# A change to a kernel

A Trainium2 kernel in raw Bass. Each change is traced through the code before it is run; then its result is given, and at the end why.

## The inputs

From the reference program:

~~~python
D_MODEL = 1024
BATCH = 1
SEQ = 256
DEPTH = 1
N_META = 16
CHUNK = 128
PAD = CHUNK - N_META
CONF_WIDTH = D_MODEL
CONF_KERNEL = 31
SSM_INNER = 2 * D_MODEL
SSM_HEAD_DIM = 64
SSM_HEADS = SSM_INNER // SSM_HEAD_DIM
SSM_GROUPS = 4
SSM_STATE = 128
SSM_CONV = 7
XBC_WIDTH = SSM_INNER + 2 * SSM_GROUPS * SSM_STATE
N_BRANCHES = 2
N_EXPERTS = 16
CAPACITY_FACTOR = 2
EXPERT_FF = 2 * D_MODEL
OFF_CONF = 0
OFF_Z = OFF_CONF + 2 * CONF_WIDTH
OFF_XBC = OFF_Z + SSM_INNER
OFF_DT = OFF_XBC + XBC_WIDTH
OFF_GATE = OFF_DT + 2 * SSM_HEADS
IN_WIDTH = OFF_GATE + N_BRANCHES * D_MODEL
EPS = 1e-6
GLA_HEADS = 4
GLA_DK = 64
GLA_DV = 128
GLA_GATE_RANK = 16
GLA_GATE_TEMP = 16.0
GLA_CHUNK = 64
SWA_HEADS = 8
SWA_KV_HEADS = 2
SWA_HEAD_DIM = 64
SWA_WINDOW = 128
SWA_BLOCK = 128
PEER_HEADS = 8
PEER_N_KEYS = 128
PEER_N_EXPERTS = PEER_N_KEYS * PEER_N_KEYS
PEER_QUERY_DIM = 256
PEER_TOPK = 16
PEER_TOKEN_BLOCK = 128
RMS_EPS = 1e-6
GLA_QK_WIDTH = GLA_HEADS * GLA_DK
def setup_inputs(seed=0):
    out = dict(first_inputs(seed))
    for name, value in second_inputs(seed + 1).items():
        if name != "x":
            out[name + "_2"] = value
    return out
def setup_inputs(seed=0):
    import zlib
    import numpy as np
    out = dict(_drawn_inputs(seed))
    spreads = {}
    factors = {'b_conf_dw': 3.736,
     'conf_ln_g': 6.147,
     'conf_ln_b': 6.094,
     'b_ssm_conv': 3.054,
     'ssm_d': 6.537,
     'w_ssm_norm': 4.605,
     'w_norm_ffn': 3.852,
     'norm1_g_2': 7.273,
     'norm2_g_2': 64.0,
     'b_gla_alpha_2': 8.0,
     'gla_norm_g_2': 24.645,
     'swa_sinks_2': 40.28,
     'swa_norm_g_2': 64.0,
     'final_g_2': 8.111}
    for name, (base, spread) in spreads.items():
        noise = np.random.default_rng([zlib.crc32(name.encode()), seed]).standard_normal(out[name].shape)
        drawn = base * np.exp(spread * noise) if base else spread * noise
        out[name] = __import__('jax').numpy.asarray(drawn.astype(out[name].dtype))
    for name, factor in factors.items():
        out[name] = (out[name] * factor).astype(out[name].dtype)
    return out
~~~

## The kernel

This version passes the check below. Parts that the changes do not touch are left out, as marked.

~~~python
from contextlib import ExitStack
import concourse.bass as bass
from concourse import mybir
P = 128
F32 = mybir.dt.float32
F32R = mybir.dt.float32r
U32 = mybir.dt.uint32
ACT = mybir.ActivationFunctionType
ALU = mybir.AluOpType
AX_X = mybir.AxisListType.X
D = 1024
KT = D // P
SEQ = 256
# ... lines 14 to 167 left out
def in_projection(nc, s):
    w = s.w
    BANKS = 4
# ... lines 171 to 204 left out
    with nc.Block() as block:
# ... lines 206 to 209 left out
        def _(pe):
            for i, (kind, m, unit, c) in enumerate(tiles):
                for at, ready, src, bank, done in ((SUM_AT, conf_done, s.conf, 4, summed), (VAR_AT, squared, squares, 5, var)):
                    if (kind, m) == at:
# ... lines 214 to 218 left out
                if i >= BANKS:
                    pe.wait_ge(evacuated, i - BANKS + 1)
                bank = s.ps[:, i % BANKS, :]
# ... lines 222 to 232 left out
        def _(act):
# ... lines 234 to 237 left out
            for i, (kind, m, unit, c) in enumerate(tiles):
# ... lines 239 to 251 left out
                src = s.ps[:, i % BANKS, 0:T]
                if kind == "a":
                    ins = act.activation(s.cpad[:, m, CONF_PAD:CONF_PAD + T], src, ACT.Copy)
# ... lines 255 to 258 left out
                elif kind == "x":
                    ins = act.activation(s.xpad[:, m, SSM_PAD:SSM_PAD + T], src, ACT.Copy)
# ... lines 261 to 266 left out
                else:
                    for j, (t0, n) in enumerate(TT):
                        ins = act.activation(s.dt_raw[0:n, j, :], s.ps[0:n, i % BANKS, j * 64:j * 64 + 64], ACT.Copy)
# ... lines 270 to 326 left out
SCANS = (FWD, BWD)
SCAN_COLS = [sum(n for _, n, _ in scan) for scan in SCANS]
DECAYS = 4
def ssd_prepare(nc, s):
# ... lines 331 to 353 left out
    with nc.Block() as block:
        @block.vector
        def _(dve):
# ... lines 357 to 365 left out
            for g in range(GROUPS):
                dve.wait_ge(cb, 3 * (g + 1))
                for j, (t0, n) in enumerate(TT):
                    for scan, mask, off in ((FWD, s.upto, 0), (BWD, s.since, SCAN_COLS[0])):
                        c0, width, at = scan[j]
                        last = dve.tensor_tensor(s.cb[0:n, g, off + at:off + at + width],
# ... lines 372 to 378 left out
        def _(act):
            for j, (t0, n) in enumerate(TT):
                for q in range(IT // 4):
                    i = 4 * j + q
                    act.wait_ge(xt, i + 1)
                    act.activation(s.x_tok[0:n, j, 512 * q:512 * q + 512], s.ps[0:n, 5 + i % 3, :], ACT.Copy)\
# ... lines 385 to 415 left out
def ssd_scan(nc, s):
# ... lines 417 to 451 left out
    with nc.Block() as block:
# ... lines 453 to 456 left out
        def _(pe):
# ... lines 458 to 465 left out
            for i in range(PASSES):
                h, d = i // 2, i % 2
                for r, at in enumerate(ADA_PASSES):
                    if i in at:
                        ada_products(pe, r, at.index(i))
# ... lines 471 to 478 left out
                for j, (t0, n) in enumerate(TT):
                    c0, width, at = SCANS[d][j]
                    last = pe.matmul(out[:, c0:c0 + width], xd(i)[0:n, j, :], s.decays[i % DECAYS][0:n, at:at + width],
# ... lines 482 to 487 left out
        def _(act):
            def scale_x(i):
# ... lines 490 to 492 left out
                for j, (t0, n) in enumerate(TT):
                    last = act.activation(xd(i)[0:n, j, :], s.x_tok[0:n, j, 64 * h:64 * h + 64], ACT.Copy,
# ... lines 495 to 498 left out
            for i in range(PASSES):
                h, d = i // 2, i % 2
                if i in (at.stop + 3 for at in ADA_PASSES):
                    r = i // 22
                    act.wait_ge(ada_done, r + 1)
                    for j in range(4):
                        act.activation(s.modrow[32 * j:32 * j + 1, r, :], s.ps[32 * j:32 * j + 1, 6 + r % 2, :],
                                       ACT.Copy).then_inc(ada_row, 1)
# ... lines 507 to 524 left out
        def _(dve):
# ... lines 526 to 531 left out
            def exponents(i):
# ... lines 533 to 536 left out
                for j, (t0, n) in enumerate(TT):
                    c0, width, at = SCANS[d][j]
                    dve.tensor_scalar(s.decays[i % DECAYS][0:n, at:at + width], s.ps[0:n, i % ROWS, c0:c0 + width],
# ... lines 540 to 554 left out
def project(nc, s, name, units, tiles, src, n, evacuate):
    BANKS = 8
# ... lines 557 to 560 left out
    with nc.Block() as block:
# ... lines 562 to 565 left out
        def _(pe):
            for i, (unit, c, width) in enumerate(tiles):
                wt = s.w.wait(pe, unit)
                if i >= BANKS:
                    pe.wait_ge(out, i - BANKS + 1)
                for k in range(kt):
                    last = pe.matmul(s.ps[0:width, i % BANKS, 0:n], wt[:, k, c:c + width], src[:, k, :],
# ... lines 573 to 575 left out
        def _(dve):
            for i, (_, _, width) in enumerate(tiles):
                dve.wait_ge(tiled, i + 1)
                evacuate(dve, i, s.ps[0:width, i % BANKS, 0:n]).then_inc(out, 1)
# ... lines 580 to 598 left out
def route(nc, s):
# ... lines 600 to 605 left out
    with nc.Block() as block:
# ... lines 607 to 611 left out
        def _(pe):
# ... lines 613 to 645 left out
            for half in range(2):
                for m in range(KT):
                    i = KT * half + m
                    if i >= 3:
                        pe.wait_ge(gathered_out, i - 2)
                    for j, (t0, n) in enumerate(TT):
                        for part in (s.tok_hi, s.tok_lo):
                            last = pe.matmul(s.ps[:, 5 + i % 3, 0:SLOTS // 2], part[0:n, j, P * m:P * m + P],
                                             s.onehot[0:n, j, SLOTS // 2 * half:SLOTS // 2 * (half + 1)],
# ... lines 655 to 657 left out
        def _(act):
            for j, (t0, n) in enumerate(TT):
                for q in range(2):
                    i = 2 * j + q
                    act.wait_ge(tok, i + 1)
                    act.activation(s.tok_hi[0:n, j, 512 * q:512 * q + 512], s.ps[0:n, 5 + i % 3, :], ACT.Copy)\
# ... lines 664 to 666 left out
            for half in range(2):
                for m in range(KT):
                    i = KT * half + m
                    act.wait_ge(gathered, i + 1)
                    act.activation(s.picked[:, m, SLOTS // 2 * half:SLOTS // 2 * (half + 1)],
                                   s.ps[:, 5 + i % 3, 0:SLOTS // 2], ACT.Copy).then_inc(gathered_out, 1)
            act.wait_ge(gathered_out, 2 * KT)
        @block.vector
        def _(dve):
# ... lines 676 to 697 left out
            for r in range(ROUNDS):
                at = slice(8 * r, 8 * r + 8)
                link(dve.max(s.top[:, at], s.work[:, :]))
                link(dve.max_index(s.top_at[:, at], s.top[:, at], s.work[:, :]))
                if r + 1 < ROUNDS:
                    link(dve.match_replace(s.work[:, :], s.top[:, at], s.work[:, :], -1.0))
# ... lines 704 to 710 left out
            for j in range(3):
                for half in range(2):
                    last = dve.tensor_scalar(s.onehot[:, j, SLOTS // 2 * half:SLOTS // 2 * (half + 1)],
                                             s.ps[:, 3 + half, 0:SLOTS // 2], s.row[:, j:j + 1], None, ALU.is_equal)
# ... lines 715 to 730 left out
def experts(nc, s):
# ... lines 732 to 743 left out
    with nc.Block() as block:
# ... lines 745 to 764 left out
        def _(pe):
            for sem in (products, turned, down, scattered):
                pe.sem_inc(sem, FIRST)
            with pe.Fori(0, EXPERTS) as e:
# ... lines 769 to 777 left out
                for c in range(2):
# ... lines 779 to 784 left out
                    for j in range(2):
                        wd = arrived(pe, e, 8 + 2 * c + j).rearrange("p (q n) -> p q n", q=4)
                        for q in range(4):
                            for half in range(2):
                                last = pe.matmul(s.ps[HALF * half:HALF * half + CAP, 5, :],
                                                 s.hidden_t[:, c, q, HALF * j:HALF * j + CAP],
                                                 wd[:, q, 512 * half:512 * half + 512],
# ... lines 792 to 801 left out
        def _(act):
            with act.Fori(0, EXPERTS) as e:
# ... lines 804 to 809 left out
                act.activation(s.y[:, :], s.ps[0:PAIR, 5, :], ACT.Copy).then_inc(y_out, 1)
# ... lines 811 to 837 left out
QT = SEQ // P
SWA_HEADS = 8
def by_tokens(nc, s):
# ... lines 841 to 844 left out
    with nc.Block() as block:
# ... lines 846 to 849 left out
        def _(pe):
# ... lines 851 to 855 left out
            for j in range(QT):
# ... lines 857 to 862 left out
        def _(act):
            for j in range(QT):
                act.wait_ge(done, 2 * j + 1)
                act.activation(s.v_gla[:, j, :], s.ps[:, 2 * j, :], ACT.Copy)
                act.wait_ge(done, 2 * j + 2)
                act.activation(s.v_swa[:, j, :], s.ps[:, 2 * j + 1, 0:P], ACT.Copy).then_inc(out, 1)
            act.activation(s.r_gla[:, :, :], s.r_gla[:, :, :], ACT.Silu)
            act.wait_ge(out, QT)
# ... lines 871 to 879 left out
def linear_attention(nc, s):
    cum, names = s.cum, ("refs", "q_in", "q_exp", "q_out", "k_in", "k_exp", "k_out", "scores", "masked", "o", "o_copied",
                         "squared", "summed", "std", "done")
    refs, q_in, q_exp, q_out, k_in, k_exp, k_out, scores, masked, o_done, o_out, squared, summed, std, done = (
        s.sem(f"gla_{k}") for k in names)
    tiles = [(b, j) for b in range(GLA_BLOCKS) for j in range(QT) if GLA_BLOCK * (b + 1) > P * j]
    with nc.Block() as block:
        @block.vector
        def _(dve):
# ... lines 889 to 918 left out
            for h in range(GLA_HEADS):
                dve.wait_ge(scores, h + 1)
                dve.tensor_tensor(s.sc_gla[:, h, :, :], s.ps[:, h, :].rearrange("p (j t) -> p j t", j=QT),
# ... lines 922 to 931 left out
        def _(pool):
            pool.memset(s.causal[:, :, :], 1.0).then_inc(done, 1)
            pool.wait_ge(done, 1)
            pool.affine_select(out=s.causal[:, :, :], in_=s.causal[:, :, :], compare_op=ALU.is_ge, fill=0.0,
                               base=0, pattern=[[-P, QT], [1, SEQ]], channel_multiplier=-1).then_inc(done, 1)
        @block.scalar
        def _(act):
# ... lines 939 to 943 left out
            for h in range(GLA_HEADS):
                act.wait_ge(o_done, h + 1)
                act.activation(s.sq_gla[:, SEQ * h:SEQ * h + SEQ], s.ps[:, 4 + h % 2, 0:SEQ], ACT.Square).then_inc(squared, 1)
                act.activation(s.cat[:, h, :], s.ps[:, 4 + h % 2, 0:SEQ], ACT.Copy).then_inc(o_out, 1)
# ... lines 948 to 951 left out
        def _(pe):
            pe.wait_ge(refs, 1)
            pe.wait_ge(q_out, 1)
            for h in range(GLA_HEADS):
# ... lines 956 to 964 left out
                last.then_inc(scores, 1)
            for h in range(GLA_HEADS):
# ... lines 967 to 969 left out
                for j in range(QT):
                    last = pe.matmul(s.ps[:, 4 + h % 2, 0:SEQ], s.v_gla[:, j, GLA_DV * h:GLA_DV * h + GLA_DV],
                                     s.sc_gla[:, h, j, :], start=j == 0, stop=j == QT - 1)
# ... lines 973 to 977 left out
def window_attention(nc, s):
    PARTS = ((0, P, P), (P, 2 * P, 0))
    names = ("consts", "far", "scores", "maxed", "exp", "normed", "turned", "copied", "o", "o_out", "shift")
    consts, far, scores, maxed, exped, normed, turned, copied, o_done, o_out, shift = (s.sem(f"swa_{k}") for k in names)
    W = 3 * P
    with nc.Block() as block:
# ... lines 984 to 989 left out
                               base=P, pattern=[[-1, 2 * P]], channel_multiplier=1).then_inc(consts, 1)
            pool.wait_ge(consts, 2)
            pool.affine_select(out=s.dist[:, :], in_=s.dist[:, :], compare_op=ALU.is_ge, fill=-NEG,
                               base=-1, pattern=[[1, 2 * P]], channel_multiplier=-1).then_inc(far, 1)
        @block.tensor
        def _(pe):
            for h in range(SWA_HEADS):
                r, m = 64 * (h // 4), h % 4
                pe.matmul(s.ps[:, h, 0:P], s.q_swa[r:r + 64, m, 0:P], s.k_swa[r:r + 64, 0:P], start=True, stop=True)
                pe.matmul(s.ps[:, h, P:W], s.q_swa[r:r + 64, m, P:SEQ], s.k_swa[r:r + 64, 0:SEQ],
                          start=True, stop=True).then_inc(scores, 1)
            def turn(h):
                pe.wait_ge(normed, h + 1)
                if h >= 2:
                    pe.wait_ge(copied, h - 1)
                for q in range(3):
                    last = pe.matmul(s.ps[:, h % 2, P * q:P * q + P], s.sc_swa[:, h, P * q:P * q + P], s.ident[:, :],
                                     is_transpose=True, start=True, stop=True)
                last.then_inc(turned, 1)
            turn(0)
            for h in range(SWA_HEADS):
                r, m = 64 * (h // 4), h % 4
                if h + 1 < SWA_HEADS:
                    turn(h + 1)
                pe.wait_ge(copied, h + 1)
                out, v = s.ps[r:r + 64, 4 + m, :], s.v_swa
                pe.matmul(out[:, 0:P], v[:, 0, r:r + 64], s.p_t[:, h % 2, 0:P], start=True, stop=True)
                pe.matmul(out[:, P:SEQ], v[:, 0, r:r + 64], s.p_t[:, h % 2, P:2 * P], start=True, stop=False)
                pe.matmul(out[:, P:SEQ], v[:, 1, r:r + 64], s.p_t[:, h % 2, 2 * P:W], start=False, stop=True)\
                  .then_inc(o_done, 1)
        @block.vector
        def _(dve):
            link = lambda ins: s.dve.link(dve, ins)
            dve.wait_ge(far, 1)
            for h in range(SWA_HEADS):
                dve.wait_ge(scores, h + 1)
                for c, n, c0 in PARTS:
                    last = dve.scalar_tensor_tensor(s.sc_swa[:, h, c:c + n], s.dist[:, c0:2 * P],
                                                    -(2.0 ** -(h + 1)), s.ps[:, h, c:c + n], ALU.mult, ALU.add)
            link(last)
            for q, (c, n, _) in enumerate(PARTS):
                last = dve.tensor_reduce(s.max_swa[:, q, :], s.sc_swa[:, :, c:c + n], AX_X, ALU.max)
            link(last)
            for q in range(2):
                last = dve.tensor_tensor(s.max_swa[:, q, :], s.max_swa[:, q, :], s.col("sinks"), ALU.max)
            link(last)
            for q in range(2):
                last = dve.tensor_tensor(s.sink[:, q, :], s.col("sinks"), s.max_swa[:, q, :], ALU.subtract)
            link(last)
            dve.tensor_scalar(s.max_swa[:, :, :], s.max_swa[:, :, :], -1.0, None, ALU.mult).then_inc(maxed, 1)
            dve.wait_ge(exped, 1)
            link(dve.tensor_tensor(s.sum_swa[:, :, :], s.sum_swa[:, :, :], s.sink[:, :, :], ALU.add))
            link(dve.reciprocal(s.sum_swa[:, :, :], s.sum_swa[:, :, :]))
            for h in range(SWA_HEADS):
                for q, (c, n, _) in enumerate(PARTS):
                    last = dve.tensor_scalar(s.sc_swa[:, h, c:c + n], s.sc_swa[:, h, c:c + n],
                                             s.sum_swa[:, q, h:h + 1], None, ALU.mult)
                last.then_inc(normed, 1)
            for m in range(4):
                dve.wait_ge(o_done, m + 5)
                last = dve.tensor_copy(s.cat[:, 4 + m, :], s.ps[:, 4 + m, 0:SEQ])
            link(last)
        @block.scalar
        def _(act):
            act.wait_ge(maxed, 1)
            act.activation(s.sink[:, :, :], s.sink[:, :, :], ACT.Exp)
            for h in range(SWA_HEADS):
                for q, (c, n, _) in enumerate(PARTS):
                    last = act.activation(s.sc_swa[:, h, c:c + n], s.sc_swa[:, h, c:c + n], ACT.Exp,
                                          bias=s.max_swa[:, q, h:h + 1], accum_out=s.sum_swa[:, q, h:h + 1])
            last.then_inc(exped, 1)
            for h in range(SWA_HEADS):
                act.wait_ge(turned, h + 1)
                if h >= 2:
                    act.wait_ge(o_done, h - 1)
                act.activation(s.p_t[:, h % 2, :], s.ps[:, h % 2, 0:W], ACT.Copy).then_inc(copied, 1)
KEYS = 128
PEER_HEADS = 8
TOPK = 16
LISTS = PEER_HEADS * TOPK
# ... lines 1070 to 1091 stand in the diff
                wt = w.wait(pe, u_q + m // 4)
                if m >= BANKS:
                    pe.wait_ge(query_out, m - BANKS + 1)
                for k in range(KT):
                    last = pe.matmul(s.ps[:, m % BANKS, 0:SEQ], wt[:, k, P * (m % 4):P * (m % 4) + P], s.m2[:, k, :],
                                     start=k == 0, stop=k == KT - 1)
                last.then_inc(query, 1)
                if m:
                    score(m - 1)
            score(QUERIES - 1)
            for b in range(BATCHES):
                pe.wait_ge(lists, b + 1)
                for j in range(QT):
                    for q in range(3):
                        last = pe.matmul(s.ps[HALF * b:HALF * b + HALF, j, P * q:P * q + P],
                                         s.lists[:, b, q, HALF * j:HALF * j + HALF], s.ident[:, :],
                                         start=True, stop=True)
# ... lines 1109 to 1131 stand in the diff
                rows = slice(HALF * b, HALF * b + HALF)
                for j in range(QT):
                    act.activation(s.lists_t[rows, :, P * j:P * j + P],
                                   s.ps[rows, j, 0:3 * P].rearrange("p (q t) -> p q t", q=3), ACT.Copy).then_inc(turned_out, 1)
            act.wait_ge(turned_out, BATCHES * QT)
        @block.vector
        def _(dve):
            link = link_of(dve)
            def top16(values, best, where):
                n = len(values)
                for i in range(n):
                    last = dve.max(best[i][:, 0:8], values[i])
                link(last)
                for i in range(n):
                    last = dve.max_index(where[i][:, 0:8], best[i][:, 0:8], values[i])
                link(last)
                for i in range(n):
                    last = dve.match_replace(values[i], best[i][:, 0:8], values[i], -3.0e38)
                link(last)
                for i in range(n):
                    last = dve.max(best[i][:, 8:16], values[i])
                link(last)
# ... lines 1154 to 1168 stand in the diff
                link(dve.tensor_tensor(s.cand[:, :, :, :], v1.unsqueeze(3).to_broadcast(shape),
                                       v2.unsqueeze(2).to_broadcast(shape), ALU.add))
                flat = s.cand[:, :, :, :].rearrange("p h a b -> p h (a b)")
                gate = s.lists[:, b, 2, :].rearrange("p (h k) -> p h k", h=PEER_HEADS)
                top16([flat[:, h, :] for h in range(PEER_HEADS)], [gate[:, h, :] for h in range(PEER_HEADS)],
                      [s.pair[:, h, :] for h in range(PEER_HEADS)])
                dve.tensor_scalar(s.half_i[:, 0, :, :], s.pair[:, :, :], 4, None, ALU.logical_shift_right)
                link(dve.tensor_scalar(s.half_i[:, 1, :, :], s.pair[:, :, :], TOPK - 1, None, ALU.bitwise_and))
                link(dve.tensor_copy(s.half_f[:, :, :, :], s.half_i[:, :, :, :]))
                link(dve.tensor_copy(s.first[:, :], gate[:, :, 0:1].rearrange("p h o -> p (h o)")))
                dve.tensor_tensor(gate, gate, s.first[:, :].unsqueeze(2).to_broadcast([P, PEER_HEADS, TOPK]), ALU.subtract)\
                   .then_inc(shifted, 1)
                for q in range(2):
                    hit = s.cand[:, :, :, :]
                    link(dve.tensor_tensor(hit.rearrange("p h k a -> p (h k) a"),
                                           s.half_f[:, q, :, :].rearrange("p h k -> p (h k)").unsqueeze(2).to_broadcast([P, LISTS, TOPK]),
                                           s.iota[:, 0:TOPK].unsqueeze(1).to_broadcast([P, LISTS, TOPK]), ALU.is_equal))
                    link(dve.tensor_tensor(hit, hit, s.place_f[:, PEER_HEADS * q:PEER_HEADS * (q + 1), :].unsqueeze(2)
                                           .to_broadcast(shape), ALU.mult))
                    link(dve.tensor_reduce(s.lists[:, b, q, :], hit.rearrange("p h k a -> p (h k) a"), AX_X, ALU.add))
                dve.wait_ge(exped, b + 1)
                link(dve.tensor_reduce(s.first[:, :], gate, AX_X, ALU.add))
                link(dve.reciprocal(s.first[:, :], s.first[:, :]))
                dve.tensor_tensor(gate, gate, s.first[:, :].unsqueeze(2).to_broadcast([P, PEER_HEADS, TOPK]), ALU.mult)\
                   .then_inc(lists, 1)
TOKENS = 4
BANKS_W = 4
BODY = BANKS_W * TOKENS
def peer_weights(nc, s):
    e1, e2, gate = (s.lists_t[:, q, :] for q in range(3))
    hot1, gated, hot2, product, out, m2_hi, m2_lo = (
        s.sem(f"weights_{k}") for k in ("hot1", "gated", "hot2", "product", "out", "m2_hi", "m2_lo"))
    shape = [P, TOKENS, KEYS]
    with nc.Block() as block:
        @block.sync
        def _(sp):
            for q in range(PEER_SLOTS):
                sp.dma_start(s.v_rows[:, q, :], s.d["peer_v"][:, q, :]).then_inc(s.v_in[q], 16)
            sp.wait_ge(m2_lo, 1)
            for q in range(PEER_SLOTS):
                sp.dma_start(s.u_rows[:, q, :], s.d["peer_u"][q]).then_inc(s.u_in[q], 16)
        @block.vector
        def _(dve):
            dve.wait_ge(m2_hi, 1)
            dve.tensor_tensor(s.m2_lo[:, :, :], s.m2, s.m2_hi[:, :, :].bitcast(F32), ALU.subtract).then_inc(m2_lo, 1)
            with dve.Fori(0, SEQ // BODY) as g:
                for b in range(BANKS_W):
                    dve.wait_ge(product, BANKS_W * g + b + 1)
                    at = bass.ds(g * BODY + b * TOKENS, TOKENS)
                    for hot, e, sem in ((s.hot1, e1, hot1), (s.hot2, e2, hot2)):
                        dve.tensor_tensor(hot[:, b, :, :], s.iota[:, 0:KEYS].unsqueeze(1).to_broadcast(shape),
                                          e[:, at].unsqueeze(2).to_broadcast(shape), ALU.is_equal).then_inc(sem, 1)
        @block.gpsimd
        def _(pool):
            with pool.Fori(0, SEQ // BODY) as g:
                for b in range(BANKS_W):
                    pool.wait_ge(hot1, BANKS_W * g + b + 1)
                    pool.tensor_tensor(s.hot1[:, b, :, :], s.hot1[:, b, :, :],
                                       gate[:, bass.ds(g * BODY + b * TOKENS, TOKENS)].unsqueeze(2).to_broadcast(shape),
                                       ALU.mult).then_inc(gated, 1)
        @block.tensor
        def _(pe):
            pe.sem_inc(product, BANKS_W)
            with pe.Fori(0, SEQ // BODY) as g:
                for b in range(BANKS_W):
                    pe.wait_ge(gated, BANKS_W * g + b + 1)
                    pe.wait_ge(hot2, BANKS_W * g + b + 1)
                    pe.wait_ge(out, BANKS_W * g + b + 1)
                    for t in range(TOKENS):
                        last = pe.matmul(s.ps[:, b, P * t:P * t + P], s.hot1[:, b, t, :], s.hot2[:, b, t, :],
                                         start=True, stop=True)
                    last.then_inc(product, 1)
        @block.scalar
        def _(act):
            act.activation(s.m2_hi[:, :, :], s.m2, ACT.Copy).then_inc(m2_hi, 1)
            act.sem_inc(out, BANKS_W)
            with act.Fori(0, SEQ // BODY) as g:
                for b in range(BANKS_W):
                    act.wait_ge(product, BANKS_W * g + b + 1 + BANKS_W)
                    act.activation(s.weight[:, bass.ds(g * BODY + b * TOKENS, TOKENS), :],
                                   s.ps[:, b, :].rearrange("p (t e) -> p t e", t=TOKENS), ACT.Copy).then_inc(out, 1)
# ... lines 1250 to 1252 left out
def peer_experts(nc, s):
# ... lines 1254 to 1270 left out
    def v_products(pe, g, q, stop=False):
# ... lines 1272 to 1274 left out
        for a, v, sem in ((s.act_hi, s.v_hi, act_lo), (s.act_lo, s.v_hi, v_lo), (s.act_hi, s.v_lo, None)):
            for j in range(QT):
                for half in range(2):
                    last = pe.matmul(s.ps[:, 4 + 2 * j + half, :], a[:, q % 2, P * j:P * j + P],
                                     v[:, 512 * half:512 * half + 512], start=False, stop=stop and sem is None,
# ... lines 1280 to 1283 left out
    def upper_u(act, g, q):
        arrived(act, s.u_in, g, q)
        act.activation(s.u_hi[:, :], s.u_rows[:, q % PEER_SLOTS, :], ACT.Copy).then_inc(u_hi, 1)
# ... lines 1287 to 1290 left out
    with nc.Block() as block:
# ... lines 1292 to 1321 left out
        def _(act):
            def key(g, q, last=False):
# ... lines 1324 to 1329 left out
                act.activation(s.act_hi[:, q % 2, :], s.act2[:, q % 2, :], ACT.Copy).then_inc(act_hi, 1)
                arrived(act, s.v_in, g, q)
                act.wait_ge(used, i + FIRST)
                act.activation(s.v_hi[:, :], s.v_rows[:, q % PEER_SLOTS, :], ACT.Copy).then_inc(v_hi, 1)
# ... lines 1334 to 1340 left out
            for bank in range(4):
                act.activation(s.y2[:, bank // 2, 512 * (bank % 2):512 * (bank % 2) + 512], s.ps[:, 4 + bank, :],
                               ACT.Copy).then_inc(y_out, 1)
# ... lines 1344 to 1367 left out
def peer_residual(nc, s):
    turned, added = s.sem("resid_turned"), s.sem("resid_added")
    with nc.Block() as block:
        @block.tensor
        def _(pe):
            for k in range(KT):
                for j in range(QT):
# ... lines 1375 to 1384 left out
def second_block(nc, s, opener, first_part):
    mod = lambda i: s.mod[:, KT * i:KT * i + KT]
    u0 = s.in2_first
    with ExitStack() as stage:
# ... lines 1389 to 1391 left out
        s.v_gla, s.v_swa = sb("v_gla", [P, QT, 512]), sb("v_swa", [P, QT, P])
# ... lines 1393 to 1407 left out
        with ExitStack() as inner:
            sb = opener(inner)
            s.ref, s.keys = sb("ref", [P, 2 * GLA_BLOCKS]), sb("keys", [P, 2, KEPT[-1]])
            s.sc_gla, s.causal = sb("sc_gla", [P, GLA_HEADS, QT, SEQ]), sb("causal", [P, QT, SEQ])
# ... lines 1412 to 1423 left out
    with ExitStack() as stage:
        sb = opener(stage)
        s.q_peer, s.peer_keys = sb("q_peer", [P, 2 * PEER_HEADS, SEQ]), sb("peer_keys", [P, 2, KEYS])
        s.keys_in = start_load(nc, s, "keys", s.peer_keys[:, :, :], s.d["peer_keys"].rearrange("a d n -> d a n"))
        s.peer_s = sb("peer_s", [P, QT, 2 * PEER_HEADS, KEYS])
        s.best, s.place = (sb(k, [P, QT, 2 * PEER_HEADS, TOPK], dt) for k, dt in (("best", F32), ("place", U32)))
        s.place_f, s.cand = sb("place_f", [P, 2 * PEER_HEADS, TOPK]), sb("cand", [P, PEER_HEADS, TOPK, TOPK])
        s.pair, s.half_i = sb("pair", [P, PEER_HEADS, TOPK], U32), sb("half_i", [P, 2, PEER_HEADS, TOPK], U32)
        s.half_f, s.first = sb("half_f", [P, 2, PEER_HEADS, TOPK]), sb("first", [P, PEER_HEADS])
        s.lists = sb("lists", [P, QT, 3, LISTS])
        peer_lists(nc, s)
    first_part.close()
    with ExitStack() as stage:
# ... lines 1437 to 1441 left out
        s.y2 = flat[:, 0:QT * D].rearrange("p (j n) -> p j n", j=QT)
# ... lines 1443 to 1456 left out
def build_program(nc, d, out):
    s = Core()
    s.nc, s.d, s.out = nc, d, out
    with ExitStack() as whole:
# ... lines 1461 to 1463 left out
        s.sem = lambda name: whole.enter_context(nc.semaphore(name))
        s.ps = whole.enter_context(nc.psum_tensor("ps", [P, 8, 512], F32))
# ... lines 1466 to 1485 left out
        with ExitStack() as mixer:
# ... lines 1487 to 1497 left out
            with ExitStack() as stage:
# ... lines 1499 to 1506 left out
                flat, at = s.u[:, :, :].rearrange("p k t -> p (k t)"), 0
                cut = {}
                for k, n in (("dt", 192), ("a", 192), ("neg_cs", 192), ("a_exp", 64), ("csT", T), ("xd", 4 * 192), ("c_act", KT)):
                    cut[k], at = flat[:, at:at + n], at + n
# ... lines 1511 to 1593 left out
def layout(x):
# ... lines 1595 to 1629 left out
    arrays["peer_keys"] = np.stack([np.asarray(x["peer_keys_1_2"])[0].T, np.asarray(x["peer_keys_2_2"])[0].T])
# ... lines 1631 to 1642 left out
~~~

## The check

Each version is built for the chip and then run in the instruction-level simulator with its race detector on. The run must end, and the outputs must be finite and agree with the reference within bounds. A version can fail by a data race, a semaphore race, a deadlock, NaN or inf, wrong values, a read of memory that it has not written, or a refusal by the build. The simulator fills memory that was never written with NaN and refuses most reads of bytes that still belong to an earlier tile. The race detector takes semaphore waits and drains, with what follows from them, as order. Queue order serves between TensorE's matmuls and transposes, except in the row-tile case below; on another engine it does not order a compute instruction's write after an earlier compute instruction's read, whatever the distance. It also counts as data races, when nothing orders them, two engines on one PSUM bank and 32-partition quadrant, reads included; two matmuls from different row tiles of one tiling mode into one bank and quadrant; and two Pool instructions in which different Q7 cores both read or both write the same 16 partitions, the cores being counted from each operand's start partition. A wait on an engine's compute instruction covers its earlier compute instructions. Most reads of SBUF or PSUM bytes last written under another tensor's name are refused, padding included.

## Change 1, to the kernel above

~~~diff
--- before.py
+++ after.py
@@ -1070,22 +1070,24 @@
 def peer_lists(nc, s):
     link_of = lambda dve: (lambda ins: s.dve.link(dve, ins))
     w, u_q = s.w, s.in2_first + 7
-    BANKS, GROUP, BATCHES = 4, 4, 2
+    BANKS, BATCHES = 4, 2
     QUERIES = 2 * PEER_HEADS
     names = ("query", "query_out", "scores", "scores_out", "shifted", "exp", "lists", "turned", "turned_out")
     query, query_out, scores, scores_out, shifted, exped, lists, turned, turned_out = (s.sem(f"peer_{k}") for k in names)
+    def scores_at(h, j):
+        return s.ps[:, 4 + h % 4, 2 * P * j:2 * P * j + 2 * P]
     with nc.Block() as block:
         @block.tensor
         def _(pe):
             def score(m):
-                g, half = m // GROUP, m % 2
+                h, half = m // 2, m % 2
                 pe.wait_ge(query_out, m + 1)
-                if g >= 2:
-                    pe.wait_ge(scores_out, QT * (g - 1))
+                if h >= 4:
+                    pe.wait_ge(scores_out, QT * (h - 3))
                 for j in range(QT):
-                    last = pe.matmul(s.ps[:, 4 + 2 * (g % 2) + j, P * (m % GROUP):P * (m % GROUP) + P],
-                                     s.q_peer[:, m, P * j:P * j + P], s.peer_keys[:, half, :], start=True, stop=True)
-                if m % GROUP == GROUP - 1:
+                    last = pe.matmul(scores_at(h, j)[:, P * half:P * half + P], s.q_peer[:, m, P * j:P * j + P],
+                                     s.peer_keys[:, half, :], start=True, stop=True)
+                if half:
                     last.then_inc(scores, 1)
             pe.wait_ge(s.keys_in, 16)
             for m in range(QUERIES):
@@ -1109,23 +1111,22 @@
                 last.then_inc(turned, 1)
         @block.scalar
         def _(act):
-            def scores_of(g):
-                act.wait_ge(scores, g + 1)
+            def scores_of(h):
+                act.wait_ge(scores, h + 1)
                 for j in range(QT):
-                    act.activation(s.peer_s[:, j, :, :].rearrange("p (a h) n -> p h a n", a=2)[:, 2 * g:2 * g + 2],
-                                   s.ps[:, 4 + 2 * (g % 2) + j, :].rearrange("p (h a n) -> p h a n", h=2, a=2),
-                                   ACT.Copy).then_inc(scores_out, 1)
+                    act.activation(s.peer_s[:, j, :, :].rearrange("p (a h) n -> p h a n", a=2)[:, h],
+                                   scores_at(h, j).rearrange("p (a n) -> p a n", a=2), ACT.Copy).then_inc(scores_out, 1)
             def exp_of(b):
                 act.wait_ge(shifted, b + 1)
                 act.activation(s.lists[:, b, 2, :], s.lists[:, b, 2, :], ACT.Exp).then_inc(exped, 1)
             for m in range(QUERIES):
                 act.wait_ge(query, m + 1)
                 act.activation(s.q_peer[:, m, :], s.ps[:, m % BANKS, 0:SEQ], ACT.Copy).then_inc(query_out, 1)
-                if m % GROUP == 0 and m:
-                    scores_of(m // GROUP - 1)
-                if m == QUERIES - 2:
+                if m % 2 == 0 and m:
+                    scores_of(m // 2 - 1)
+                if m == QUERIES - 3:
                     exp_of(0)
-            scores_of(QUERIES // GROUP - 1)
+            scores_of(PEER_HEADS - 1)
             exp_of(1)
             for b in range(BATCHES):
                 act.wait_ge(turned, b + 1)
@@ -1154,15 +1155,15 @@
                 for i in range(n):
                     last = dve.max_index(where[i][:, 8:16], best[i][:, 8:16], values[i])
                 link(last)
-            def best_of(g):
-                dve.wait_ge(scores_out, QT * (g + 1))
-                at = [(j, half, h) for j in range(QT) for half in range(2) for h in (0, 1)]
-                where = [PEER_HEADS * half + 4 * j + 2 * (g % 2) + h for j, half, h in at]
-                top16([s.peer_s[:, j, PEER_HEADS * half + 2 * g + h, :] for j, half, h in at],
-                      [s.best[:, g // 2, i, :] for i in where], [s.place[:, g // 2, i, :] for i in where])
+            def best_of(h):
+                dve.wait_ge(scores_out, QT * (h + 1))
+                at = [(j, half) for j in range(QT) for half in range(2)]
+                where = [PEER_HEADS * half + 4 * j + h % 4 for j, half in at]
+                top16([s.peer_s[:, j, PEER_HEADS * half + h, :] for j, half in at],
+                      [s.best[:, h // 4, i, :] for i in where], [s.place[:, h // 4, i, :] for i in where])
             for b in range(BATCHES):
-                best_of(2 * b)
-                best_of(2 * b + 1)
+                for h in range(4 * b, 4 * b + 4):
+                    best_of(h)
                 shape = [P, PEER_HEADS, TOPK, TOPK]
                 v1, v2 = s.best[:, b, 0:PEER_HEADS, :], s.best[:, b, PEER_HEADS:2 * PEER_HEADS, :]
                 dve.tensor_copy(s.place_f[:, :, :], s.place[:, b, :, :])
~~~

### Trace

1. The hunks, in order.
- Hunk 1: `GROUP` is dropped and `scores_at(h, j)` is added, bank `4 + h % 4`, columns `256*j` to `256*j+256`. `score(m)` now uses `h = m // 2`, waits `scores_out >= QT*(h-3)` for `h >= 4`, writes 128 columns at `P*half` and increments `scores` on each odd `m`.
- Hunk 2: `scores_of(h)` copies one head, two copies of 256 columns, into `s.peer_s`. It is called at even `m > 0` with `m//2 - 1`, and at the end with 7. `exp_of(0)` moves from `m == 14` to `m == 13`.
- Hunk 3: `best_of(h)` waits `scores_out >= QT*(h+1)` and handles four lists per call. Batch `b` calls it for `h = 4b .. 4b+3`.
- Constants: `QT = 2`, `QUERIES = 16`, `PEER_HEADS = 8`, `BANKS = 4`. No buffer changes shape.

2. Score matmuls. Head h writes bank `4 + h%4`. The columns are 0:128 for j=0 half 0, 128:256 for j=0 half 1, 256:384 for j=1 half 0, and 384:512 for j=1 half 1. All 512 fp32 columns are written, each output inside one bank. Does one `start=True` spoil its neighbour's columns? The Trainium skill, "PSUM — Partial Sum Buffer", states that such a matmul clears the written-bits of the bank and not the data. Each matmul here is `start=True, stop=True` with nothing accumulating, so the data stand. The query products use banks `m % 4`, 0 to 3, apart from 4 to 7. All operands span 128 partitions, so no row tiles differ.

3. Counts. `scores` rises at m = 1, 3, ..., 15, so it equals h+1 once head h is complete. The increment sits on the last matmul of the head, and matmuls complete in program order. `scores_out` rises twice per `scores_of`, giving `2(h+1)` after head h and 16 at the end. Can ScalarE read a bank TensorE is still writing? `act.wait_ge(scores, h + 1)` precedes both copies. Can TensorE overwrite too early? Head 4 reuses bank 4 and waits `scores_out >= 2`, both copies of head 0. Head 7 reuses bank 7 and waits 8, both copies of head 3. Between those waits TensorE writes other banks only. Both directions are closed.

4. Layout of the copy. The view `"p (a h) n -> p h a n"` at `[:, h]` has shape [P, 2, 128] and addresses rows h and 8+h of `peer_s[:, j]`. The source `"p (a n) -> p a n"` has a = half. `best_of` reads row `PEER_HEADS*half + h`, which matches. The old code mapped m = 4g + 2h' + half to head 2g + h', which equals `m // 2`, so the head numbering is unchanged. The slots `8*half + 4*j + h%4` in `best[:, h//4]` equal the old `2*(g%2) + h'` in `best[:, g//2]`. Four calls fill all 16 slots of a batch before `v1, v2` are read, and each `top16` ends in `link(last)`. ScalarE reading PSUM and writing fp32 SBUF is legal. `match_replace` on head h touches rows h and 8+h, while ScalarE writes the rows of later heads, which are disjoint bytes.

5. ScalarE order, run by hand. At m=2 comes `scores_of(0)`, at m=4 head 1, at m=6 head 2, at m=8 head 3, at m=10 head 4, at m=12 head 5, at m=13 `exp_of(0)`, at m=14 head 6, then head 7 and `exp_of(1)`. TensorE order is query 0, query 1, score 0, query 2, score 1, and so on to query 15, score 14, score 15.

6. Does `scores_of(m//2 - 1)` block on something behind it? At m=2 it needs `scores >= 1`, which is score(1). That follows query 2 on TensorE and needs `query_out >= 2`, given at ScalarE's m=1. At m=8 it needs score(7), which needs `query_out >= 8`, given at m=7. At m=14 it needs score(13), which needs `query_out >= 14` and `scores_out >= 6`, given at m=13 and m=6. The last call needs score(15), which needs `query_out >= 16` and `scores_out >= 8`, given at m=15 and m=8. Query m waits `query_out >= m-3`, always behind ScalarE's position. Every TensorE wait on `query_out` or `scores_out` is met by ScalarE work placed earlier.

7. Does the moved `exp_of(0)` close a cycle? It waits `shifted >= 1`. VectorE gives that after `best_of(0..3)`, whose last wait is `scores_out >= 8`, reached by `scores_of(3)` at m=8, five trips earlier. The printed VectorE lines up to `.then_inc(shifted, 1)` hold no other cross-engine wait. ScalarE stalls at m=13 only until VectorE finishes. VectorE then waits `exped >= 1`, increments `lists`, and starts `best_of(4)` needing 10 (m=10), 12 (m=12), 14 (m=14) and 16 (final call). `exp_of(1)` waits `shifted >= 2` after the final call, so all 16 increments are already issued. TensorE's wait on `lists` comes after `score(15)`, so it holds back no score. No cycle exists.

8. Neighbours of the moved `Exp`. It rewrites `s.lists[:, 0, 2, :]` in place, behind `shifted`, and VectorE reads it behind `dve.wait_ge(exped, b + 1)`. The ScalarE instructions on either side write `q_peer[:, 13]` and `q_peer[:, 14]`, which share no bytes with it. The Trainium skill, "ScalarE: Activation LUTs", lists copy among the functions in every table set, so the interleaving needs no other table.

9. Semaphore ambiguity. `scores` has one incrementing engine, TensorE, and `scores_out` has one, ScalarE, whose queue is strict FIFO. Each wait value is therefore met by one definite increment: 2, 4, 6, 8 for TensorE and 2 to 16 for VectorE. No clear is involved.

10. The later transposing products into banks 0 and 1 wait `lists >= b+1`, and they follow score(15), which waited `query_out >= 16`, so ScalarE's reads of banks 0 to 3 are over. Banks 4 to 7 at block entry were already the score banks, all four, so the entry condition does not widen. Head 0 still writes first into bank 4, and banks 6 and 7 are now first written at m=4 and m=6, where the old order had both at m=4. The bodies of `s.dve.link` and `w.wait` are left out and untouched by the diff.

11. Weighing. Steps 3, 6 and 7 find each wait satisfied and sufficient, step 4 finds the same data in the same slots, and no buffer grows. The riskiest new access is head 4's first matmul into bank 4 over head 0's scores, closed by `pe.wait_ge(scores_out, QT * (h - 3))`. The next is the earlier `exp_of(0)`, closed because `scores_of(3)` stands at m=8. The version is expected to pass.

Verdict before the run: it passes the check (chance of passing: 92 in 100).

### Result

The version passed the check.

## Why change 1 passed

A near version failed with a data race:

~~~text
PsumBankConflict: PSUM bank conflict (core 0): PE WRITE(ps) and the earlier Activation READ(ps) both use PSUM bank 4, partitions 0-31, and nothing orders them: the earlier instruction is Activation instruction #623 and engine PE is only synchronized with Activation instructions through #622.
Prior Instruction I-6903 : ACT Activation wait:S[peer_scores]>=1 out=[dt.float32@peer_s_set:[[4096, 128], [1024, 2], [1, 128]]] in=[dt.float32@ps_set+2048:[[4096, 128], [1, 256]], 0, 1, 0] func=ActivationFunctionType.Copy  update:S[peer_scores_out]++1
[cut]
~~~

From that version to this one:

~~~diff
--- before.py
+++ after.py
@@ -1076,5 +1076,5 @@
     query, query_out, scores, scores_out, shifted, exped, lists, turned, turned_out = (s.sem(f"peer_{k}") for k in names)
     def scores_at(h, j):
-        return s.ps[:, 4 + 2 * (h // 2 % 2) + j, 2 * P * (h % 2):2 * P * (h % 2) + 2 * P]
+        return s.ps[:, 4 + h % 4, 2 * P * j:2 * P * j + 2 * P]
     with nc.Block() as block:
         @block.tensor
~~~

The weak point is the PSUM bank that ScalarE reads while TensorE scores the next head. The deciding rule comes from the Trainium skill, "PSUM — Partial Sum Buffer": two engines on one bank and quadrant collide even at disjoint columns. The message agrees with it.

`s.ps[:, 4 + h % 4, ...]` gives heads 0 to 3 banks 4 to 7, one each. Bank 4 is next written by head 4, behind `pe.wait_ge(scores_out, QT * (h - 3))`, value 2, both copies of head 0.

The near version used bank `4 + 2 * (h // 2 % 2) + j`, so heads 0 and 1 shared banks 4 and 5 at columns 0:256 and 256:512. The reader in the message, I-6903, waits `peer_scores >= 1` and reads 256 columns at `ps_set+2048`, bank 4: the j=0 copy of `scores_of(0)`. The writer is cut from the message. It is likely the j=0 matmul of `score(2)`, head 1. Its one wait, `query_out >= 3`, is met by the `q_peer` copy at m=2, just before that read and likely #622. The `scores_out` wait starts at `h >= 4`.

Before the change a shared bank was read once per group, after all four writes. On a chip: not run.

The trace in hindsight. Step 3 decided it: with one bank per head, "Between those waits TensorE writes other banks only", and the waits 2 and 8 for heads 4 and 7 recount correctly. Step 11 ranked head 4's reuse of bank 4 as the riskiest access. The near version broke on the next head writing the bank being read, which step 3 closed in that one sentence. Step 4 rested on `s.dve.link` ordering VectorE instructions, step 7 on it holding no cross-engine wait, and step 10 named it and `w.wait` as left out. The pass settles these for the simulator, along with the move of `exp_of(0)` to m=13.

To carry over. When a change makes PSUM evacuation finer, here per head instead of per group, list which bank TensorE writes next while each copy runs. Disjoint columns of one bank and quadrant do not separate two engines; a different bank or a wait on the copy does.
